# A change to a kernel

A Trainium2 kernel in Tile. Each change is traced through the code before it is run; then its result is given, and at the end why.

## The inputs

From the reference program:

~~~python
D_MODEL = 2048
BATCH = 1
SEQ = 512
DEPTH = 1
D_SSM = D_MODEL
SSM_HEAD_DIM = 64
N_SSM_HEADS = D_SSM // SSM_HEAD_DIM
SSM_GROUPS = 4
D_STATE = 128
CONV_WIDTH = 4
CONV_PAD = (2, 1)
CHUNK = 128
D_XBC = D_SSM + 2 * SSM_GROUPS * D_STATE
N_ATTN_HEADS = D_MODEL // 128
QK_NOPE_DIM = 128
QK_ROPE_DIM = 64
V_HEAD_DIM = 128
D_ATTN = N_ATTN_HEADS * V_HEAD_DIM
Q_LORA = 3 * D_MODEL // 8
KV_LORA = D_MODEL // 4
Q_BLOCK = 128
ROPE_THETA = 10000.0
EPS = 1e-6
D_IN = D_SSM + D_XBC + 2 * N_SSM_HEADS + Q_LORA + KV_LORA + QK_ROPE_DIM + D_ATTN + 2 * D_MODEL
kernel_name = "bidir_hybrid_ssd_mla_gated_merge"
_drawn_inputs = setup_inputs
def setup_inputs(seed: int = 0) -> dict:
    key = jax.random.key(seed)
    ks = jax.random.split(key, 24)
    f32 = jnp.float32
    def nrm(k, shape, fan_in):
        return jax.random.normal(k, shape, f32) * (fan_in ** -0.5)
    def gain(k, shape):
        return 1.0 + 0.02 * jax.random.normal(k, shape, f32)
    def a_log(k):
        return jnp.log(jax.random.uniform(k, (DEPTH, N_SSM_HEADS), f32, minval=1.0, maxval=16.0))
    def dt_bias(k):
        lo, hi = math.log(0.001), math.log(0.1)
        dt = jnp.exp(jax.random.uniform(k, (DEPTH, N_SSM_HEADS), f32) * (hi - lo) + lo)
        return dt + jnp.log(-jnp.expm1(-dt))
    x = jax.random.normal(ks[0], (BATCH, SEQ, D_MODEL), f32)
    offsets = jax.random.randint(ks[1], (BATCH, 1), 0, 4096, dtype=jnp.int32)
    positions = (jnp.arange(SEQ, dtype=jnp.int32)[None, :] + offsets).astype(jnp.int32)
    return {
        "x": x,
        "positions": positions,
        "norm_w": gain(ks[2], (DEPTH, D_MODEL)),
        "w_in": nrm(ks[3], (DEPTH, D_MODEL, D_IN), D_MODEL),
        "conv_w": nrm(ks[4], (DEPTH, CONV_WIDTH, D_XBC), CONV_WIDTH),
        "conv_b": 0.02 * jax.random.normal(ks[5], (DEPTH, D_XBC), f32),
        "a_log_fwd": a_log(ks[6]),
        "a_log_bwd": a_log(ks[7]),
        "dt_bias_fwd": dt_bias(ks[8]),
        "dt_bias_bwd": dt_bias(ks[9]),
        "d_skip": gain(ks[10], (DEPTH, N_SSM_HEADS)),
        "ssm_norm_w": gain(ks[11], (DEPTH, D_SSM)),
        "q_norm_w": gain(ks[12], (DEPTH, Q_LORA)),
        "w_uq": nrm(ks[13], (DEPTH, Q_LORA, N_ATTN_HEADS * (QK_NOPE_DIM + QK_ROPE_DIM)), Q_LORA),
        "kv_norm_w": gain(ks[14], (DEPTH, KV_LORA)),
        "w_ukv": nrm(ks[15], (DEPTH, KV_LORA, N_ATTN_HEADS * (QK_NOPE_DIM + V_HEAD_DIM)), KV_LORA),
        "w_proj_ssm": nrm(ks[16], (DEPTH, D_SSM, D_MODEL), D_SSM),
        "w_proj_attn": nrm(ks[17], (DEPTH, D_ATTN, D_MODEL), D_ATTN),
        "w_out": nrm(ks[18], (DEPTH, D_MODEL, D_MODEL), D_MODEL),
        "final_norm_w": gain(ks[19], (D_MODEL,)),
    }
def setup_inputs(seed=0):
    import zlib
    import numpy as np
    out = dict(_drawn_inputs(seed))
    spreads = {}
    factors = {'norm_w': 3.88,
     'conv_b': 29.896,
     'd_skip': 64.0,
     'ssm_norm_w': 49.088,
     'q_norm_w': 8.0,
     'w_uq': 2.819,
     'kv_norm_w': 8.0,
     'final_norm_w': 8.487}
    for name, (base, spread) in spreads.items():
        noise = np.random.default_rng([zlib.crc32(name.encode()), seed]).standard_normal(out[name].shape)
        drawn = base * np.exp(spread * noise) if base else spread * noise
        out[name] = __import__('jax').numpy.asarray(drawn.astype(out[name].dtype))
    for name, factor in factors.items():
        out[name] = (out[name] * factor).astype(out[name].dtype)
    return out
~~~

## The kernel

This version passes the check below. Parts that the changes do not touch are left out, as marked.

~~~python
import math
from collections import deque
import numpy as np
import concourse.bacc as bacc
import concourse.bass as bass
import concourse.tile as tile
from concourse import mybir
from concourse.bass_utils import run_bass_kernel_spmd
F32 = mybir.dt.float32
F32R = mybir.dt.float32r
I32 = mybir.dt.int32
AF = mybir.ActivationFunctionType
ALU = mybir.AluOpType
AX = mybir.AxisListType
P = 128
D = 2048
SEQ = 512
# ... lines 18 to 28 left out
C_SSM, C_XBC, C_DT, C_QA, C_KVA, C_KR, C_ZA, C_GS, C_GA = 0, 2048, 5120, 5184, 5952, 6464, 6528, 8576, 10624
# ... lines 30 to 34 left out
V_NORM, V_CW, V_CB, V_SN, V_QN, V_KN, V_DTB, V_ALOG = 0, 16, 112, 136, 152, 158, 162, 163
# ... lines 36 to 39 left out
def _split_const(v, bits):
    parts, rest = [], v
    for b in bits:
# ... lines 43 to 45 left out
        parts.append(part)
        rest -= part
    parts.append(float(np.float32(rest)))
    return parts
PI_PARTS = _split_const(TWO_PI, (11, 11))
MAGIC = 1.5 * 2.0 ** 23
AHEAD = 60
LOAD_AHEAD = 160
def build(tc, a):
# ... lines 55 to 57 left out
    def open_pool(name, bufs=1, side="left", **kw):
# ... lines 59 to 62 left out
    def close_pool(name):
        opened.pop(name).__exit__(None, None, None)
    manual = tc.manual_schedule(engines={mybir.EngineType.PE})
    manual.__enter__()
    cm_ps = tc.tile_pool(name="ps", bufs=1, space=bass.MemoryType.PSUM)
    ps = cm_ps.__enter__()
# ... lines 69 to 73 left out
    gp = open_pool("gp")
    wp = open_pool("wp")
# ... lines 76 to 85 left out
    xbc_d = [[scratch(f"xbc_d{g}_{i}") for i in range(6)] for g in range(GROUPS)]
    qkv_d = [scratch(f"qkv_d{i}") for i in range(10)]
    rq_d, rkv_d = scratch("rq_d"), scratch("rkv_d")
    zs_d, gs_d, ga_d, ms_d = ([[scratch(f"{n}{t}_{b}") for b in range(4)] for t in range(TT)]
# ... lines 90 to 92 left out
    h_d = {w: scratch(f"h_{w}", 2048) for w in ("x21", "S3")}
    OPS = ("x11", "x12", "x21", "x22", "S1", "S2", "S3", "S4")
    yn_d, o_d = ({w: scratch(f"{n}_{w}", 2048) for w in OPS} for n in ("yn", "o"))
# ... lines 96 to 105 left out
    def mm(n="mm"):
        return ps.tile([P, SEQ], F32, tag="mm", bufs=3, name=n)
    def pa(n="pa"):
        return ps.tile([P, SEQ], F32, tag="pa", bufs=2, name=n)
    def pb(n="pb"):
        return ps.tile([P, SEQ], F32, tag="pb", bufs=2, name=n)
    def pc(n="pc"):
        return ps.tile([P, SEQ], F32, tag="pc", bufs=1, name=n)
    ahead = [0]
    def wchunk(src, n):
        with tc.high_priority(offset=ahead[0]):
            raw = wp.tile([P, 1024], F32, tag="wraw", bufs=3, name="wraw")[:, :n]
            nc.sync.dma_start(raw, src)
            h = wp.tile([P, 1024], F32R, tag="wh", bufs=3, name="wh")[:, :n]
            l = wp.tile([P, 1024], F32R, tag="wl", bufs=3, name="wl")[:, :n]
            act.copy(h, raw)
            (dve if ahead[0] else pool).tensor_sub(l, raw, h.bitcast(F32))
        return h, l
    def mm3(out, wh, wl, xh, xl, start, stop):
        pe.matmul(out, wh, xh, start=start, stop=False)
        pe.matmul(out, wh, xl, start=False, stop=False)
        pe.matmul(out, wl, xh, start=False, stop=stop)
    def gemm(out, chunks, xh, xl):
        total = sum(c[2] for c in chunks)
        for src, k0, nk in chunks:
            h, l = wchunk(src, nk * P)
            for k in range(nk):
                mm3(out, h[:, k * P:(k + 1) * P], l[:, k * P:(k + 1) * P],
                    xh[:, k0 + k, :], xl[:, k0 + k, :], k0 + k == 0, k0 + k == total - 1)
# ... lines 135 to 153 left out
    for t in range(TT):
# ... lines 155 to 165 left out
        for i in range(2):
            cs = slice(i * D // 2, (i + 1) * D // 2)
            if t >= TT - 2 and i == 1:
                act.activation(xt[:, cs], xt[:, cs], AF.Copy, scale=r)
            else:
                dve.tensor_scalar_mul(xt[:, cs], xt[:, cs], r)
        xs_t.append(xt)
    tps = [mm(), mm(), mm(), pa(), pa(), pb(), pb(), pc()]
    def x_turn(k, t):
        pe.transpose(tps[k % 8][:, t * P:(t + 1) * P], xs_t[t][:, k * P:(k + 1) * P], ident)
    def x_out(k):
        nw = vec[:, V_NORM + k:V_NORM + k + 1]
        act.activation(h_h[:, k, :], tps[k % 8], AF.Copy, scale=nw)
# ... lines 179 to 185 left out
    for k in range(8):
        tps[k] = (mm, mm, mm, pa, pa, pb, pb, pc)[k]()
# ... lines 188 to 193 left out
    def in_gemm(tile_i, n="mm"):
        return gemm(mm(n), win(tile_i), h_h, h_l)
# ... lines 196 to 203 left out
    for _ in range(5):
# ... lines 205 to 208 left out
    ahead[0] = AHEAD
# ... lines 210 to 214 left out
    def dt_make(new):
# ... lines 216 to 220 left out
        tc.keep_in_program_order(act.activation(an, vec[0:64, V_ALOG:V_ALOG + 1], AF.Exp))
# ... lines 222 to 239 left out
    def dt_turn():
        tp = pb()
# ... lines 242 to 246 left out
    def dt_sums():
        sm = pa()
# ... lines 249 to 252 left out
        tot = pb()
# ... lines 254 to 257 left out
    def r_sum(sq, n, new):
        rp = pc("rp")
        pe.matmul(rp, ones, sq, start=True, stop=True)
        vv = new("vv")
        dve.tensor_scalar(vv, rp, 1.0 / n, EPS, ALU.mult, ALU.add)
        return small_rsqrt(vv, SEQ, new)
    class Fill:
        def __init__(self):
            self.q = deque()
            self.done = set()
        def add(self, key, gen):
            self.q.append((key, gen))
        def step(self):
            key, gen = self.q[0]
            try:
                return next(gen)
            except StopIteration:
                self.q.popleft()
# ... lines 276 to 283 stand in the diff
        def all(self):
            while self.q:
                self.step()
    def run(gen):
        for _ in gen:
            pass
    def gemm_steps(out, chunks, xh, xl):
        total = sum(c[2] for c in chunks)
        for src, k0, nk in chunks:
            h, l = wchunk(src, nk * P)
            for k in range(nk):
                mm3(out, h[:, k * P:(k + 1) * P], l[:, k * P:(k + 1) * P],
                    xh[:, k0 + k, :], xl[:, k0 + k, :], k0 + k == 0, k0 + k == total - 1)
                yield 3
    fill = Fill()
    def st(name):
        return gp.tile([P, SEQ], F32, tag="st", bufs=3, name=name)
    def conv_silu(pst, ch, o, new):
        w = lambda k: vec[:, V_CW + ch * CW + k:V_CW + ch * CW + k + 1]
        acc = new("cacc")
        act.activation(acc, pst, AF.Identity, bias=vec[:, V_CB + ch:V_CB + ch + 1], scale=w(2))
# ... lines 305 to 309 left out
    def xbc_gen(g, i, new):
        p_ = mm("xbc")
        yield from gemm_steps(p_, win(T_XBC + 6 * g + i), h_h, h_l)
        put(xbc_d[g][i], conv_silu(p_, (4 * g + i, 16 + g, 20 + g)[max(0, i - 3)], st("xbc"), new))
    def za_gen(i):
        p_ = mm("za")
        yield from gemm_steps(p_, win(T_ZA + i), h_h, h_l)
        g_ = st("za")
        act.activation(g_, p_, AF.Silu)
        put(za_d[i], g_)
    def qkv_gen(i, sq, new):
        p_ = mm("qkv")
        yield from gemm_steps(p_, win(T_QKV + i), h_h, h_l)
        g_ = st("qkv")
# ... lines 324 to 331 left out
    def split_into(hi_, lo_, raw, sign=1):
        if sign == 1:
            act.copy(hi_, raw)
            dve.tensor_sub(lo_, raw, hi_.bitcast(F32))
        else:
            act.activation(hi_, raw, AF.Copy, scale=-1.0)
            dve.scalar_tensor_tensor(lo_, raw, -1.0, hi_.bitcast(F32), ALU.mult, ALU.subtract)
    def view4(t):
        return t.rearrange("p (k t) -> p k t", k=4)
    def raw_load(src, q):
        t = wp.tile([P, 1024], F32, tag="wraw", bufs=3, name="xraw")
        nc.sync.dma_start(t, src[:, q * 1024:(q + 1) * 1024])
        return t
    class Ops:
        def __init__(self, src):
            self.src, self.raws, self.view = src, {}, {}
        def load(self, which):
            self.raws[which] = [raw_load(self.src[which], q) for q in range(2)]
        def split(self, which, op):
            for q, t in enumerate(self.raws.pop(which)):
                ks = slice(4 * q, 4 * q + 4)
                split_into(op[:, 0, ks], op[:, 1, ks], view4(t), -1 if which == "S2" else 1)
            self.view[which] = lambda s, j, i: op[:, s, j, i * P:(i + 1) * P]
    def w_load(t, w, cp, kh, cb, m):
        with tc.high_priority(offset=LOAD_AHEAD):
            nc.sync.dma_start(t, a[w][cp, kh, cb, m])
        return t
    def w_more(t, w, cp, kh, cb, m, ahead_=AHEAD):
        with tc.high_priority(offset=ahead_):
            pool.dma_start(t, a[w][cp, kh, cb, m], accum_op=ALU.add)
    def w_split(raw):
        with tc.high_priority(offset=AHEAD):
            h = wp.tile([P, 1024], F32R, tag="wh", bufs=3, name="wh")
            l = wp.tile([P, 1024], F32R, tag="wl", bufs=3, name="wl")
            split_into(h, l, raw)
        return h, l
    def w_tile(tag):
        with tc.high_priority(offset=LOAD_AHEAD):
            if tag == "w":
                return wp.tile([P, 1024], F32, tag="wraw", bufs=3, name="wraw")
            return cols.tile([P, 1024], F32, tag=tag, bufs=4, name=tag)
    def sum_tile(tag):
        if tag == "kk" or tag == "u" and kk:
            return kk.tile([P, SEQ], F32, tag="kk", bufs=2, name=tag)
        return part_.tile([P, SEQ], F32, tag=tag, bufs=2, name=tag)
    def evict(banks, tag):
        out = []
        with tc.high_priority(offset=AHEAD):
            for b in banks:
                out.append(sum_tile(tag))
                act.copy(out[-1], b)
        return out
    later = deque()
    def after(n, f):
        later.append([n, f])
    def product_done():
        for e in later:
# ... lines 389 to 401 stand in the diff
            if extra:
                extra(m, raw)
            if pre and m == 2:
                pre()
            for i in range(2):
                for jj in range(2):
                    j = 2 * m + jj
                    xh, xl = op(0, j, i), op(1, j, i)
                    wh, wl = (t[:, jj * 512:(jj + 1) * 512] for t in (h, l))
                    pe.matmul(bs[i], xh, wh, start=(j == 0), stop=False)
# ... lines 412 to 419 stand in the diff
        def __init__(self, w, ops, r, done, fetch=None, hooks=None):
            self.w, self.ops, self.r, self.done = w, ops, r, done
            self.fetch, self.hooks = fetch or (lambda t, b: None), hooks or {}
        def hook(self, cp, name):
            for f in self.hooks.get((cp, name), ()):
                f()
        def op(self, which):
            return self.ops.view[which]
        def pre(self, t0, b):
            return lambda: [self.fetch(t0 + i, b) for i in range(2)]
        def minus_r(self, out, x, y):
            (dve.tensor_sub if self.r == 1 else dve.tensor_add)(out, x, y)
        def r_sum(self, out, x, y):
            if self.r == 1:
                dve.tensor_add(out, x, y)
            else:
                dve.scalar_tensor_tensor(out, x, -1.0, y, ALU.mult, ALU.subtract)
        def first(self, cp, name):
            return product(name, self.op("x11"), lambda m: w_load(w_tile("w"), self.w, cp, 0, 0, m))
        def second(self, cp, p1, out, extra=None, name="P2"):
            C = yield from product(name, self.op("x12"), lambda m: w_load(w_tile("w"), self.w, cp, 1, 0, m), extra,
                                   self.pre(0, 2 * cp))
            for i in range(2):
                o = out(i)
                (dve.tensor_add if self.r == 1 else dve.tensor_sub)(o, p1[i], C[i])
                self.done(i, 2 * cp, o)
        def head(self):
            a = evict((yield from self.first(0, "P1")), "p1")
# ... lines 448 to 469 stand in the diff
                with tc.high_priority(offset=AHEAD):
                    dve.tensor_add(raw, raw, Y[m])
# ... lines 472 to 494 stand in the diff
            A = yield from product("P7", self.op("S3"), lambda m: Y[m], None, self.pre(2, 2 * cp + 1))
            for i in range(2):
                self.minus_r(p5[i], p5[i], A[i])
                self.done(2 + i, 2 * cp + 1, p5[i])
                dve.tensor_add(u[i], u[i], A[i])
            self.hook(cp, "P7")
            A = yield from product("P4", self.op("x22"), lambda m: X[m], None, self.pre(2, 2 * cp))
            for i in range(2):
                self.r_sum(u[i], u[i], A[i])
                self.done(2 + i, 2 * cp, u[i])
            self.hook(cp, "P4")
    h_ops = Ops(h_d)
# ... lines 507 to 509 left out
    s_op = {w: so.tile([P, 2, 8, 256], F32R, name=w) for w in ("S1", "S2", "S4")}
    def h_sums(q):
# ... lines 512 to 520 left out
        x21, x22 = whole("x21", 1, 0), whole("x22", 1, 1)
        put(h_d["x21"][:, cs], x21)
        dve.tensor_sub(x22, x21, x22)
        keep("S1", x22)
        x11 = whole("x11", 0, 0)
        s3 = sxq("s3")
        dve.tensor_sub(s3, x11, x21)
        put(h_d["S3"][:, cs], s3)
        dve.tensor_sub(x11, x22, x11)
        keep("S2", x11)
        x12 = whole("x12", 0, 1)
        dve.tensor_add(x12, x12, x11)
        keep("S4", x12)
    for i in range(6):
        run(xbc_gen(0, (4, 5, 0, 1, 2, 3)[i], sxt))
        if i in (1, 3):
            h_sums(i // 2)
    dt_make(sxd)
    close_pool("sx")
    def h_part(which, t0, q):
# ... lines 541 to 549 stand in the diff
        h_ops.view[w] = lambda s, j, i, k0=k0, t0=t0: (h_h, h_l)[s][:, k0 + j, t0 + i * P:t0 + (i + 1) * P]
    wx = open_pool("wx", reuse_waits="tile")
    cols = part_ = wx
    for tag, n, w in (("X", 4, 1024), ("p1", 2, SEQ), ("p5", 2, SEQ), ("u", 2, SEQ), ("pad", 2, SEQ), ("Y", 4, 1024)):
        for _ in range(n):
            wx.tile([P, w], F32, tag=tag, bufs=n, name=f"{tag}_place")
    kk = None
    def gate(f, dst):
        def done(t, b, o):
            act.activation(o, o, f)
            put(dst[t][b], o)
        return done
    def h_back():
        h_ops.raws["x21"] = []
        for q in range(2):
            t = w_tile("Y")
            nc.sync.dma_start(t, h_d["x21"][:, q * 1024:(q + 1) * 1024])
# ... lines 567 to 572 stand in the diff
            run(p_.pair(cp))
    close_pool("wx")
    close_pool("so")
    sp = open_pool("sp", reuse_waits="tile")
    scn = sp.tile([P, 2 * SEQ], F32, name="scn")
    act.dma_start(scn, a["scn"])
    scan_f, scan_b = scn[:, :SEQ], scn[:, SEQ:]
    dsk = sp.tile([P, P], F32, name="dsk")[:, :NH]
# ... lines 581 to 603 left out
    def add_fill(kind, n):
        for _ in range(n):
            if kind == "za":
                fill.add("za", za_gen(za_left.pop(0)))
            else:
                i = qkv_left.pop(0)
                fill.add("qkv", qkv_gen(i, sq_q if i < 6 else sq_kv, tmp2))
    def rsqrt1(v):
        return small_rsqrt(v, 1, lambda n: hi.tile([P, 1], F32, tag={"rt": "mx", "rr": "nm"}[n], bufs=4, name=n))
    def y_norm(c, g, y):
        z = st("z")
        nc.sync.dma_start(z, zs_d[c][g])
        dve.tensor_mul(y, y, z)
# ... lines 617 to 623 stand in the diff
            pe.transpose(tp[:, i * P:(i + 1) * P], y[:, i * P:(i + 1) * P], ident)
        for i in range(4):
            k = 4 * g + i
            act.activation(y[:, i * P:(i + 1) * P], tp[:, i * P:(i + 1) * P], AF.Copy,
                           scale=vec[:, V_SN + k:V_SN + k + 1] if g < 2 else vneg[:, k - 8:k - 7])
        d = yn_d[f"x{c // 2 + 1}{g // 2 + 1}"].rearrange("p (k t) -> p k t", k=8)
        put(d[:, 4 * (g % 2):4 * (g % 2) + 4, c % 2 * P:(c % 2 + 1) * P], y.rearrange("p (k t) -> p k t", k=4))
    turns = deque()
    def ssd_group(g):
# ... lines 633 to 641 left out
        def transposed(src):
            tp = pb()
# ... lines 644 to 651 left out
            def f():
                tp = transposed(xs)
                act.copy(xT[:, :, ct * P:(ct + 1) * P], tp.rearrange("p (c k) -> p c k", c=TT))
            return f
        if g:
            fill.until(("xbc", g))
        nc.sync.dma_start(BT, xbc_d[g][4])
        nc.sync.dma_start(CT, xbc_d[g][5])
        xss = []
        for ct in range(4):
            xss.append(tmp2("xs"))
            nc.sync.dma_start(xss[ct], xbc_d[g][ct])
        act.copy(c_h, CT)
        pool.tensor_sub(c_l, CT, c_h.bitcast(F32))
        if g + 1 < GROUPS:
            for i in range(6):
# ... lines 668 to 679 stand in the diff
            dt_sums()
        post_b()
        for ct in range(4):
            post_x(ct, xss[ct])()
        gap()
        yo = sw.tile([P, TT, SEQ], F32, tag="yo", name="yo")
        yoh = yo.rearrange("p c (h k) -> p c h k", h=HPG)
        S = [None, None]
# ... lines 688 to 695 left out
        def state(dd, c, xw):
            loc = pa("loc")
            mm3(loc, b_h[:, c, :], b_l[:, c, :], xw[0], xw[1], True, True)
            if S[dd] is None:
                S[dd] = sw.tile([P, HPG, 64], F32, tag=f"S{dd}", name=f"S{dd}")
                dve.tensor_copy(flat(S[dd]), loc)
            else:
                s_ = S[dd]
                dve.tensor_mul(s_, s_, bc_heads(dec[:, c, dd * NH + g * HPG:dd * NH + (g + 1) * HPG], 64))
                dve.tensor_add(flat(s_), flat(s_), loc)
# ... lines 706 to 710 left out
        def offdiag(dd, c, s_):
            off = pa("off")
            cs = slice(c * P, (c + 1) * P)
            mm3(off, c_h[:, cs], c_l[:, cs], s_[0], s_[1], True, True)
# ... lines 715 to 720 left out
        for i in range(3):
# ... lines 722 to 725 left out
            if turns:
                y_turn(*turns.popleft())
# ... lines 728 to 731 left out
        def cb_make(c):
            cs = slice(c * P, (c + 1) * P)
            cb = pb("cb")
# ... lines 735 to 740 left out
        def seg_make(c, q):
            h0 = g * HPG + q * 4
            sums = []
            for dd, mask in ((0, scan_f), (1, scan_b)):
# ... lines 745 to 747 left out
                sums.append(tmp2("sum"))
# ... lines 749 to 761 left out
        def diag(c, q, G):
            if q == 0:
                ybs[c] = pc("yb")
# ... lines 765 to 768 left out
            if q == 1:
# ... lines 770 to 772 left out
                turns.append((c, g, y))
        last = None
        for c in range(TT):
            cb_make(c)
            for q in range(2):
                G = seg_make(c, q)
                gap()
                if q == 0 and turns:
                    y_turn(*turns.popleft())
# ... lines 782 to 786 left out
        y_turn(*turns.popleft())
        diag(*last)
        if g == 2:
            put(rkv_d, r_sum(sq_kv, KL, tmp2))
        if g == 1:
            put(rq_d, r_sum(sq_q, QL, tmp2))
# ... lines 793 to 795 left out
    fill.run(60)
    y_turn(*turns.popleft())
# ... lines 798 to 810 left out
    def compressed(i0, n, r_d, vcol, xh, xl):
        R = aw.tile([P, SEQ], F32, tag="R", bufs=2, name="R")
        nc.sync.dma_start(R, r_d)
        for i in range(n):
            raw = aw.tile([P, SEQ], F32, tag="raw", bufs=6, name="raw")
            nc.sync.dma_start(raw, qkv_d[i0 + i])
            w = vec[:, vcol + i:vcol + i + 1]
            dve.scalar_tensor_tensor(raw, raw, w, R, ALU.mult, ALU.mult)
# ... lines 819 to 825 stand in the diff
    dve.tensor_copy(ang, posi)
    dve.tensor_scalar_mul(ang, ang, cst[:, K_INV:K_INV + 1])
    dve.tensor_scalar(nn, ang, 1.0 / TWO_PI, MAGIC, ALU.mult, ALU.add)
    dve.tensor_scalar(nn, nn, -MAGIC, None, ALU.add)
    dve.tensor_scalar(nh_, nn, 2.0 ** -11, MAGIC, ALU.mult, ALU.add)
    dve.tensor_scalar(nh_, nh_, -MAGIC, 2.0 ** 11, ALU.add, ALU.mult)
    dve.tensor_sub(nl_, nn, nh_)
    c1, c2, c3 = PI_PARTS
    for q_, c_ in ((nh_, c1), (nl_, c1), (nh_, c2), (nl_, c2), (nn, c3)):
        dve.scalar_tensor_tensor(ang, q_, -c_, ang, ALU.mult, ALU.add)
    def wrap(t):
        dve.tensor_scalar(nn, t, math.pi, -TWO_PI, ALU.is_gt, ALU.mult)
        dve.tensor_add(t, t, nn)
        dve.tensor_scalar(nn, t, -math.pi, TWO_PI, ALU.is_lt, ALU.mult)
# ... lines 840 to 850 stand in the diff
        act.dma_start(k2[qd * 32:(qd + 1) * 32, :], kr_d[32:64, :])
    dve.tensor_mul(o1, k1, cosT)
    dve.tensor_mul(kt, k2, sinT)
    dve.tensor_sub(o1, o1, kt)
    dve.tensor_mul(o2, k2, cosT)
    dve.tensor_mul(kt, k1, sinT)
    dve.tensor_add(o2, o2, kt)
    for qd in range(4):
        r_ = slice(qd * 32, (qd + 1) * 32)
        act.copy(kra[r_, :], (o1, o2)[qd % 2][r_, :])
    pool.memset(krb.bitcast(F32), 0.0)
    for qd in range(2):
        r_ = slice(qd * 32, (qd + 1) * 32)
        dve.tensor_sub(krb[r_, :], (o1, o2)[qd][r_, :], kra[r_, :].bitcast(F32))
    fill.all()
    ahead[0] = AHEAD
    close_pool("aw")
    close_pool("hp")
    at = open_pool("at", side="right", reuse_waits="tile")
    qrs, vs, qks = {}, {}, {}
    def at_t(name):
        return at.tile([P, SEQ], F32, tag="t", bufs=8, name=name)
    def rope_gen(hg):
        t1 = mm("t1")
        yield from gemm_steps(t1, [(a["wur"][hg, 0], 0, 6)], cq_h, cq_l)
# ... lines 876 to 878 left out
        yield None
        t2 = mm("t2")
        yield from gemm_steps(t2, [(a["wur"][hg, 1], 0, 6)], cq_h, cq_l)
        q2, qa = at_t("q2"), at_t("qa")
        dve.tensor_mul(qa, t2, sinT)
        dve.tensor_mul(q2, t2, cosT)
# ... lines 885 to 887 left out
        for j, s_ in enumerate((q1, q2)):
            act.copy(qr[:, j, :], s_)
            dve.tensor_sub(qr[:, 2 + j, :], s_, qr[:, j, :].bitcast(F32))
        qrs[hg] = qr
        yield None
    def v_gen(hg):
# ... lines 894 to 896 left out
        for i in range(2):
            wh, wl = wchunk(a["wv"][hg, i], 1024)
            for t2 in range(2):
                vp = mm("vp")
                for t in (2 * t2, 2 * t2 + 1):
                    o = vp[:, (t % 2) * 256:(t % 2 + 1) * 256]
                    tk = slice(t * P, (t + 1) * P)
                    for k in range(4):
                        s_ = slice(k * 256, (k + 1) * 256)
                        pe.matmul(o, ckv_h[:, k, tk], wh[:, s_], start=(k == 0), stop=False)
                        pe.matmul(o, ckv_h[:, k, tk], wl[:, s_], start=False, stop=False)
                        pe.matmul(o, ckv_l[:, k, tk], wh[:, s_], start=False, stop=(k == 3))
                        yield 1.5
                vv = vp.rearrange("p (t c) -> p t c", t=2)
                sl = (slice(None), slice(2 * t2, 2 * t2 + 2), slice(i * 256, (i + 1) * 256))
                act.copy(v_h[sl], vv)
                dve.tensor_sub(v_l[sl], vv, v_h[sl].bitcast(F32))
            yield None
    def qk_gen(hd):
        qp = mm("qp")
        yield from gemm_steps(qp, [(a["wun"][hd], 0, 6)], cq_h, cq_l)
# ... lines 918 to 920 left out
        kp = mm("kp")
        yield from gemm_steps(kp, [(a["wk"][hd], 0, 4)], ckv_h, ckv_l)
# ... lines 923 to 932 left out
    def chain(*gens):
        for g_ in gens:
            yield from g_
    def part(gen):
        for n in gen:
            if n is None:
                return
            yield n
    rv = chain(rope_gen(0), v_gen(0))
    for i in range(4):
        fill.add("rv", part(rv))
    fill.add(("qk", 0), qk_gen(0))
    for hd in range(1, AH):
        fill.add(("qk", hd), qk_gen(hd))
        if hd % 4 == 1 and hd < 12:
            rv = chain(rope_gen(hd // 4 + 1), v_gen(hd // 4 + 1))
        if hd < 12 and hd % 4:
            for _ in range(2 if hd % 4 == 3 else 1):
                fill.add(("rv", hd), part(rv))
    fill.until(("qk", 0))
    fill.run(15)
    heads = {}
    def scores(hd, t):
        qh, ql, kh, kl, stack, zt = qks[hd]
        tk = slice(t * P, (t + 1) * P)
        s = pa("s")
# ... lines 959 to 964 left out
        dve.tensor_reduce(mx, s, AX.X, ALU.max)
        dve.tensor_scalar_mul(nm, mx, -SCALE)
        pr = at_t("pr")
        act.activation(pr, s, AF.Exp, bias=nm, scale=SCALE, accum_out=sm_)
# ... lines 969 to 971 left out
    def trans(hd, t):
        tk = slice(t * P, (t + 1) * P)
        pt_h, pt_l, prs = heads[hd]
        tp = pb()
# ... lines 976 to 980 left out
    def pv(hd, bank=pc):
        pt_h, pt_l, _ = heads.pop(hd)
        v_h, v_l = vs[hd // 4]
        zt = qks.pop(hd)[5]
# ... lines 985 to 995 left out
    def sums(src, cs):
        def cp(d, s_):
            return lambda: pool.dma_start(src[d][:, cs], src[s_][:, cs])
        def add(d, s_):
            return lambda: pool.dma_start(src[d][:, cs], src[s_][:, cs], accum_op=ALU.add, max_dma_last_dim=2048)
        return [(cp("S3", "x11"), cp("S1", "x21")), (add("S3", "x21"), add("S1", "x22")), (cp("S2", "S3"),),
                (add("S2", "x22"),), (cp("S4", "S2"),), (add("S4", "x12"),)]
    for step in sums(yn_d, slice(0, 2048)):
        for f in step:
            f()
    xa = xb = None
    def slot(which):
        op_pool, tag, n = (xa, "opa", 2) if which in ("x11", "x12") else (xb, "opb", 5)
        return op_pool.tile([P, 2, 8, 256], F32R, tag=tag, bufs=n, name=f"{which}_")
    y_ops, o_ops = Ops(yn_d), Ops(o_d)
    def L(ops, w):
        return lambda: ops.load(w)
# ... lines 1013 to 1020 stand in the diff
        nc.sync.dma_start(fetched[t, b], ga_d[t][b])
        fetched["m", t, b] = sum_tile("ms")
        nc.sync.dma_start(fetched["m", t, b], ms_d[t][b])
    def done_ps(t, b, o):
        dve.tensor_mul(o, o, fetched.pop((t, b)))
        nc.sync.dma_start(ms_d[t][b], o)
    def done_pa(t, b, o):
        dve.tensor_mul(o, o, fetched.pop((t, b)))
        dve.tensor_add(o, o, fetched.pop(("m", t, b)))
        def turn():
# ... lines 1031 to 1033 left out
            if b < 2:
                o_ = st("turned")
# ... lines 1036 to 1041 left out
        after(1, turn)
    m_raw, mg = {}, {}
    def m_load(b):
        return lambda: m_raw.update({b: [raw_load(m_d[b], q) for q in range(2)]})
    def m_split(b):
        def f():
            t = mg[b] = xb.tile([P, 2, 4, SEQ], F32R, tag="opb", bufs=5, name="m")
            for q, r_ in enumerate(m_raw.pop(b)):
                split_into(t[:, 0, 2 * q:2 * q + 2], t[:, 1, 2 * q:2 * q + 2], r_.rearrange("p (k t) -> p k t", k=2))
# ... lines 1051 to 1057 stand in the diff
        for i in range(2):
            tt = 2 * len(big) + i
            act.dma_start(t[:, i], a["x"][tt * P:(tt + 1) * P, :])
        big.append(t)
# ... lines 1062 to 1073 stand in the diff
        (1, "P3"): [m_split(0), m_load(1)], (1, "P7"): [m_split(1)]})
    for hd in range(AH):
        pt_h = at.tile([P, TT, SEQ], F32R, tag="pt_h", bufs=2, name="pt_h")
        pt_l = at.tile([P, TT, SEQ], F32R, tag="pt_l", bufs=2, name="pt_l")
        heads[hd] = (pt_h, pt_l, {})
        fill.until(("qk", hd))
        unit = 3 if hd < 12 else 2 if hd < AH - 1 else 7
        early = unit if hd < AH - 1 else 0
        scores(hd, 0)
        if hd:
            fill.run(early)
            trans(hd - 1, 3)
        fill.run(2 * early)
        scores(hd, 1)
        fill.run(3 * early)
        if hd:
            pv(hd - 1)
        if hd == 12:
            for step in sums(o_d, slice(0, 1024)):
                for f in step:
# ... lines 1094 to 1096 left out
        fill.run(3 * unit)
        trans(hd, 1)
        fill.run(2 * unit)
        scores(hd, 3)
        fill.run(3 * unit)
        trans(hd, 2)
        fill.run(3 * unit)
        if hd == AH - 2:
            fill.all()
            close_pool("ap")
            xa = part_ = open_pool("xa", reuse_waits="tile")
            for w in ("x11", "x12"):
# ... lines 1109 to 1114 stand in the diff
    fill.run(24)
# ... lines 1116 to 1128 stand in the diff
    for cg in range(4):
        fw.append(xa.tile([P, SEQ], F32, tag=("p1", "p5")[cg // 2], bufs=2, name=f"fw{cg}"))
        act.dma_start(fw[cg], a["fnw"][:, cg * SEQ:(cg + 1) * SEQ].broadcast_to([P, SEQ]))
    ssf = few(16).rearrange("p (t b) -> p t b", t=TT)
    last_w = {}
    def xo(t, cg):
        return big[t // 2][:, t % 2, cg * SEQ:(cg + 1) * SEQ]
    def out_chunk(acc, t, kc, h, l, start, stop):
        tk = slice(t * P, (t + 1) * P)
        for k in range(2):
            kk_ = kc * 2 + k
            mh, ml = (mg[kk_ // 4][:, s_, kk_ % 4, tk] for s_ in range(2))
# ... lines 1141 to 1144 left out
    def w_out(cg, kc):
        return w_split(w_load(w_tile("w"), "wo", cg // 2, kc // 4, cg % 2, kc % 4))
    def out_add(cg, t, acc):
        o = xo(t, cg)
        dve.tensor_add(o, o, acc)
        scr = st("scr")
# ... lines 1151 to 1153 left out
    def last_load(i):
        raw = w_load(w_tile("w"), "wo", 1, i // 4, 1, i % 4)
        if i < 2:
            if i == 0:
                last_w["op"] = xb.tile([P, 2, 2, 1024], F32R, tag="opb", bufs=5, name="keep")
            h, l = (last_w["op"][:, i, s_] for s_ in range(2))
        else:
            h, l = (xb.tile([P, 1024], F32R, tag=tag, bufs=4, name="keep") for tag in "XY")
        split_into(h, l, raw)
        last_w[i] = (h, l)
    ORDER = (0, 1, 2, 3, 6, 7, 4, 5)
    for cg in range(3):
        accs = [pa("f"), pa("f"), pb("f"), pb("f")] if cg == 1 else [mm("f"), mm("f"), mm("f"), pc("f")]
        for n, kc in enumerate(ORDER):
            h, l = w_out(cg, kc)
# ... lines 1169 to 1175 stand in the diff
        for t in range(TT):
            out_add(cg, t, accs[t])
    def finish(t):
        v = few(1)
        dve.tensor_reduce(v, ssf[:, t, :], AX.X, ALU.add)
        dve.tensor_scalar(v, v, 1.0 / D, EPS, ALU.mult, ALU.add)
        r = rsqrt1(v)
        for cg in (3, 0, 1, 2):
# ... lines 1184 to 1188 left out
            else:
                act.activation(o, o, AF.Copy, scale=r)
# ... lines 1191 to 1193 left out
    for t, acc in enumerate([pa("f"), pa("f"), pb("f"), pb("f")]):
# ... lines 1195 to 1199 left out
    close_pool("xb")
    close_pool("xa")
    close_pool("kp_")
    close_pool("wp")
# ... lines 1204 to 1208 left out
def layout(inp):
    c = np.ascontiguousarray
    w = inp["w_in"][0]
    cols = [np.arange(C_DT, C_DT + 64), np.arange(C_KR, C_KR + 64)]
    for g in range(GROUPS):
        cols.append(np.arange(C_XBC + g * 512, C_XBC + (g + 1) * 512))
        cols.append(np.arange(C_XBC + D + g * P, C_XBC + D + (g + 1) * P))
        cols.append(np.arange(C_XBC + D + 512 + g * P, C_XBC + D + 512 + (g + 1) * P))
    cols.append(np.arange(C_QA, C_QA + QL))
    cols.append(np.arange(C_KVA, C_KVA + KL))
    cols.append(np.arange(C_ZA, C_ZA + D))
    wi = c(w[:, np.concatenate(cols)].reshape(2, 8, P, N_TILES, P).transpose(3, 0, 2, 1, 4))
# ... lines 1221 to 1240 left out
        np.eye(P, dtype=f), np.ones((P, P), f), (i[:, None] <= i).astype(f), (i[:, None] >= i).astype(f),
# ... lines 1242 to 1244 left out
    return {
# ... lines 1246 to 1248 left out
        "wps": blocks(inp["w_proj_ssm"][0]), "wpa": blocks(inp["w_proj_attn"][0]), "wo": blocks(inp["w_out"][0]),
# ... lines 1250 to 1261 left out
~~~

## The check

Each version is built for the chip and then run in the instruction-level simulator with its race detector on. The run must end, and the outputs must be finite and agree with the reference within bounds. A version can fail by a data race, a semaphore race, a deadlock, NaN or inf, wrong values, a read of memory that it has not written, or a refusal by the build. The simulator fills memory that was never written with NaN and refuses most reads of bytes that still belong to an earlier tile. Tile gives a tile its slot at its first write; tiles of one tag take their slots in the order in which the code first writes them, while other ready work may be reordered; a deadlock over slots is found when the kernel is built. The race detector takes semaphore waits and drains, with what follows from them, as order. Queue order serves between TensorE's matmuls and transposes, except in the row-tile case below; on another engine it does not order a compute instruction's write after an earlier compute instruction's read, whatever the distance. It also counts as data races, when nothing orders them, two engines on one PSUM bank and 32-partition quadrant, reads included; two matmuls from different row tiles of one tiling mode into one bank and quadrant; and two Pool instructions in which different Q7 cores both read or both write the same 16 partitions, the cores being counted from each operand's start partition. A wait on an engine's compute instruction covers its earlier compute instructions. Most reads of SBUF or PSUM bytes last written under another tensor's name are refused, padding included.

## Change 1, to the kernel above

~~~diff
--- before.py
+++ after.py
@@ -276,8 +276,10 @@
                 self.done.add(key)
                 return 0
         def run(self, n):
-            while n > 0 and self.q:
-                n -= self.step()
+            got = 0
+            while n > got and self.q:
+                got += self.step()
+            return got
         def until(self, key):
             while key not in self.done:
                 self.step()
@@ -389,13 +391,13 @@
             e[0] -= 1
         while later and later[0][0] <= 0:
             later.popleft()[1]()
-    SETS = {"P1": (mm, mm), "P5": (pb, pb), "P6": (pa, pa), "P2": (mm, pc), "P3": (mm, mm), "P7": (pb, pb),
-            "P4": (mm, pc), "P1b": (pa, pa), "P2b": (mm, mm)}
-    before_ = deque(["P1", "P1"])
+    SETS = ((mm, mm), (mm, pc), (pa, pa), (pb, pb))
+    used = deque([0, 0, 3], maxlen=3)
     def turn_bank(i):
-        return SETS[before_[0]][i]("turn")
+        return SETS[used[1]][i]("turn")
     def product(name, op, chunk, extra=None, pre=None):
-        bs = [b(name) for b in SETS[name]]
+        used.append((used[-1] + 1) % 4)
+        bs = [b(name) for b in SETS[used[-1]]]
         for m in range(4):
             raw = chunk(m)
             h, l = w_split(raw)
@@ -412,8 +414,6 @@
                     pe.matmul(bs[i], xh, wl, start=False, stop=False)
                     pe.matmul(bs[i], xl, wh, start=False, stop=(j == 7))
             yield 12
-        before_.append(name)
-        before_.popleft()
         product_done()
         return bs
     class Strassen:
@@ -448,22 +448,63 @@
             yield from self.second(0, a, lambda i: sum_tile("p5"))
             b = evict((yield from self.first(1, "P1b")), "kk")
             self.p1 = (a, b)
-            yield from self.second(1, b, lambda i: sum_tile("p5"), None, "P2b")
-        def pair(self, cp, headed=False):
+        def head_end(self):
+            return self.second(1, self.p1[1], lambda i: sum_tile("ms"), None, "P2b")
+        def late(self, cp, between=None):
+            w, p1, X, Y = self.w, self.p1[cp], [], []
+            def c3(m):
+                Y.append(w_load(w_tile("Y"), w, cp, 1, 1, m))
+                X.append(w_load(w_tile("X"), w, cp, 0, 0, m))
+                return Y[m]
+            def t2(m, raw):
+                with tc.high_priority(offset=AHEAD):
+                    dve.tensor_add(X[m], X[m], raw)
+                Y[m] = w_load(w_tile("Y"), w, cp, 0, 0, m)
+                w_more(Y[m], w, cp, 0, 1, m)
+            def t4(m, raw):
+                r_ = w_load(w_tile("w"), w, cp, 1, 0, m)
+                with tc.high_priority(offset=AHEAD):
+                    dve.tensor_add(X[m], X[m], r_)
+            b3 = evict((yield from product("P3", self.op("S4"), c3, lambda m, raw: w_more(raw, w, cp, 0, 1, m))), "p5")
+            self.hook(cp, "P3")
+            if between:
+                yield from between()
+                self.hook(cp, "P2b")
+            b7 = evict((yield from product("P7", self.op("S3"), lambda m: Y[m], t2)), "ms")
+            self.hook(cp, "P7")
+            A = yield from product("P6", self.op("S2"), lambda m: X[m], t4, self.pre(2, 2 * cp))
+            for i in range(2):
+                dve.tensor_add(p1[i], p1[i], A[i])
+                dve.tensor_add(b7[i], b7[i], p1[i])
+                self.minus_r(b3[i], b3[i], p1[i])
+            self.hook(cp, "P6")
+            A = yield from product("P4", self.op("x22"), lambda m: X[m])
+            for i in range(2):
+                self.r_sum(p1[i], b7[i], A[i])
+                self.done(2 + i, 2 * cp, p1[i])
+            self.hook(cp, "P4")
+            def both():
+                self.pre(0, 2 * cp + 1)()
+                room = wp.tile([P, 1024], F32, tag="wraw", bufs=3, name="gates")
+                for i in range(2):
+                    self.fetch(2 + i, 2 * cp + 1, room[:, i * SEQ:(i + 1) * SEQ])
+            A = yield from product("P5", self.op("S1"), lambda m: Y[m], None, both)
+            for i in range(2):
+                self.r_sum(b3[i], b3[i], A[i])
+                self.done(i, 2 * cp + 1, b3[i])
+            for i in range(2):
+                self.minus_r(b7[i], A[i], b7[i])
+                self.done(2 + i, 2 * cp + 1, b7[i])
+            self.hook(cp, "P5")
+        def pair(self, cp):
             w = self.w
             X, Y = [], []
-            if not headed:
-                def c1(m):
-                    X.append(w_load(w_tile("X"), w, cp, 0, 0, m))
-                    return X[m]
-                p1 = evict((yield from product("P1", self.op("x11"), c1, lambda m, raw: w_more(raw, w, cp, 0, 1, m))), "p1")
-                self.hook(cp, "P1")
-            else:
-                p1 = self.p1[cp]
+            def c1(m):
+                X.append(w_load(w_tile("X"), w, cp, 0, 0, m))
+                return X[m]
+            p1 = evict((yield from product("P1", self.op("x11"), c1, lambda m, raw: w_more(raw, w, cp, 0, 1, m))), "p1")
+            self.hook(cp, "P1")
             def c5(m):
-                if headed:
-                    X.append(w_load(w_tile("X"), w, cp, 0, 0, m))
-                    w_more(X[m], w, cp, 0, 1, m, LOAD_AHEAD)
                 Y.append(w_load(w_tile("Y"), w, cp, 1, 1, m))
                 return X[m]
             def t2(m, raw):
@@ -472,23 +513,20 @@
             def t4(m, raw):
                 with tc.high_priority(offset=AHEAD):
                     dve.tensor_add(X[m], X[m], raw)
-            def t4_alone(m, raw):
-                t4(m, w_load(w_tile("w"), w, cp, 1, 0, m))
             p5 = evict((yield from product("P5", self.op("S1"), c5, t2)), "p5")
             self.hook(cp, "P5")
-            A = yield from product("P6", self.op("S2"), lambda m: X[m], t4_alone if headed else None)
-            u = p1 if headed else [sum_tile("u") for _ in range(2)]
+            A = yield from product("P6", self.op("S2"), lambda m: X[m])
+            u = [sum_tile("u") for _ in range(2)]
             for i in range(2):
                 dve.tensor_add(u[i], p1[i], A[i])
                 self.minus_r(p5[i], p5[i], u[i])
             self.hook(cp, "P6")
-            if not headed:
-                yield from self.second(cp, p1, lambda i: p1[i], t4)
-                self.hook(cp, "P2")
+            yield from self.second(cp, p1, lambda i: p1[i], t4)
+            self.hook(cp, "P2")
             B = yield from product("P3", self.op("S4"), lambda m: Y[m], lambda m, raw: w_more(raw, w, cp, 0, 1, m),
                                    self.pre(0, 2 * cp + 1))
             for i in range(2):
-                o = sum_tile("ms" if headed else "p1")
+                o = sum_tile("p1")
                 self.r_sum(o, p5[i], B[i])
                 self.done(i, 2 * cp + 1, o)
             self.hook(cp, "P3")
@@ -541,9 +579,6 @@
         t = h_ops.raws[which][q]
         h, l = part_of(1, 0, q)
         split_into(h, l, view4(t))
-    h_ops.load("S3")
-    for q in range(2):
-        h_part("S3", 256, q)
     for w in s_op:
         h_ops.view[w] = lambda s, j, i, w=w: s_op[w][:, s, j, i * P:(i + 1) * P]
     for w, k0, t0 in (("x11", 0, 0), ("x12", 8, 0), ("x22", 8, 256), ("S3", 0, 256)):
@@ -567,6 +602,8 @@
             h_ops.raws["x21"].append(t)
     gates = [Strassen(*g_) for g_ in (("wz", h_ops, 1, gate(AF.Silu, zs_d)), ("wgs", h_ops, 1, gate(AF.Sigmoid, gs_d)),
                                       ("wga", h_ops, 1, gate(AF.Sigmoid, ga_d)))]
+    gates[0].hooks = {(0, "P1"): [lambda: h_ops.load("S3")],
+                      (0, "P5"): [lambda: [h_part("S3", 256, q) for q in range(2)]]}
     gates[2].hooks = {(1, "P7"): [h_back, lambda: [h_part("x21", 256, q) for q in range(2)]]}
     for p_ in gates:
         for cp in range(2):
@@ -617,7 +654,7 @@
         s_ = ssz[:, 4 * c + g:4 * c + g + 1]
         act.activation(z, y, AF.Square, accum_out=s_)
         dve.tensor_scalar(s_, s_, 1.0 / 512, EPS, ALU.mult, ALU.add)
-        dve.tensor_scalar_mul(y, y, rsqrt1(s_))
+        act.activation(y, y, AF.Copy, scale=rsqrt1(s_))
     def y_turn(c, g, y):
         tp = pb("turn")
         for i in range(4):
@@ -668,12 +705,12 @@
                 fill.add(("xbc", g + 1) if i == 5 else "xbc", xbc_gen(g + 1, i, tmp2))
         for kind, n in ((("qkv", 4),), (("qkv", 4),), (("qkv", 2), ("za", 1)), (("za", 10),))[g]:
             add_fill(kind, n)
-        left = [(10 * 48, 10 * 48, 9 * 48, 10 * 48)[g], 18]
+        total = (10 * 48, 10 * 48, 9 * 48, 10 * 48)[g]
+        shares = [0.7] * 2 + [0.8] * 6 + [1.25] * 10
+        left = [0, total * 1.0 / sum(shares)]
         def gap():
-            n = left[0] // left[1]
-            left[0] -= n
-            left[1] -= 1
-            fill.run(n)
+            left[0] += shares.pop(0) * left[1]
+            left[0] -= fill.run(left[0])
         gap()
         if g == 0:
             dt_turn()
@@ -819,7 +856,9 @@
             act.copy(xh[:, i, :], raw)
             dve.tensor_sub(xl[:, i, :], raw, xh[:, i, :].bitcast(F32))
     compressed(0, 6, rq_d, V_QN, cq_h, cq_l)
+    fill.run(48)
     compressed(6, 4, rkv_d, V_KN, ckv_h, ckv_l)
+    fill.run(36)
     posi = aw.tile([P, SEQ], I32, tag="a", bufs=6, name="posi")
     act.dma_start(posi, a["pos"].broadcast_to([P, SEQ]))
     ang, ang2, nn, nh_, nl_ = (aw.tile([P, SEQ], F32, tag="a", bufs=6, name=n) for n in ("ang", "ang2", "nn", "nh_", "nl_"))
@@ -840,11 +879,13 @@
         dve.tensor_add(t, t, nn)
         lim = float(np.nextafter(np.float32(math.pi), np.float32(0)))
         dve.tensor_scalar(t, t, lim, -lim, ALU.min, ALU.max)
+    fill.run(36)
     dve.tensor_scalar(ang2, ang, math.pi / 2, None, ALU.add)
     wrap(ang)
     act.activation(sinT, ang, AF.Sin)
     wrap(ang2)
     act.activation(cosT, ang2, AF.Sin)
+    fill.run(48)
     k1, k2, o1, o2, kt = (aw.tile([P, SEQ], F32, tag="a", bufs=6, name=n) for n in ("k1", "k2", "o1", "o2", "kt"))
     for qd in range(4):
         act.dma_start(k1[qd * 32:(qd + 1) * 32, :], kr_d[0:32, :])
@@ -1013,8 +1054,8 @@
     def C(ops, w):
         return lambda: ops.split(w, slot(w))
     fetched = {}
-    def fetch_ps(t, b):
-        fetched[t, b] = st("gate")
+    def fetch_ps(t, b, room=None):
+        fetched[t, b] = st("gate") if room is None else room
         nc.sync.dma_start(fetched[t, b], gs_d[t][b])
     def fetch_pa(t, b):
         fetched[t, b] = st("gate")
@@ -1051,7 +1092,7 @@
         return f
     o_half = sums(o_d, slice(1024, 2048))
     def o_sums(n):
-        return lambda: [f() for f in o_half[n]]
+        return lambda: [tc.keep_in_program_order(f()) for f in o_half[n]]
     big = []
     def residual():
         t = xa.tile([P, 2, D], F32, tag="opa", bufs=2, name="big")
@@ -1062,12 +1103,12 @@
     def m_room(b):
         mg[b] = xb.tile([P, 2, 4, SEQ], F32R, tag="opb", bufs=5, name="m")
     wps = Strassen("wps", y_ops, -1, done_ps, fetch_ps, {
-        (0, "P5"): [C(y_ops, "S4"), L(y_ops, "S3"), o_sums(0)], (0, "P6"): [C(y_ops, "S3"), L(y_ops, "x22"), o_sums(1)],
-        (0, "P3"): [C(y_ops, "x22"), L(o_ops, "x11"), o_sums(2)],
-        (0, "P7"): [C(o_ops, "x11"), L(o_ops, "x12"), o_sums(3)], (0, "P4"): [C(o_ops, "x12"), o_sums(4)],
-        (1, "P5"): [L(o_ops, "S1"), o_sums(5)], (1, "P6"): [C(o_ops, "S1"), L(o_ops, "S2")],
-        (1, "P3"): [C(o_ops, "S2"), L(o_ops, "S4")], (1, "P7"): [C(o_ops, "S4"), L(o_ops, "S3")],
-        (1, "P4"): [C(o_ops, "S3"), L(o_ops, "x22")]})
+        (0, "P3"): [L(y_ops, "S2"), C(y_ops, "S2")], (0, "P2b"): [L(y_ops, "x22"), C(y_ops, "x22")],
+        (0, "P7"): [L(y_ops, "S1"), C(y_ops, "S1"), o_sums(0)], (0, "P6"): [L(o_ops, "x11"), o_sums(1)],
+        (0, "P4"): [C(o_ops, "x11"), L(o_ops, "x12"), o_sums(2)], (0, "P5"): [C(o_ops, "x12"), o_sums(3)],
+        (1, "P3"): [L(o_ops, "S1"), o_sums(4)], (1, "P7"): [C(o_ops, "S1"), L(o_ops, "S2"), o_sums(5)],
+        (1, "P6"): [C(o_ops, "S2"), L(o_ops, "S4")], (1, "P4"): [C(o_ops, "S4"), L(o_ops, "S3")],
+        (1, "P5"): [C(o_ops, "S3"), L(o_ops, "x22")]})
     wpa = Strassen("wpa", o_ops, -1, done_pa, fetch_pa, {
         (0, "P1"): [C(o_ops, "x22")],
         (1, "P1"): [residual], (1, "P6"): [lambda: m_room(2), lambda: m_room(3)], (1, "P2"): [residual, m_load(0)],
@@ -1109,6 +1150,7 @@
                 y_ops.load(w)
                 y_ops.split(w, slot(w))
             kk = kp_
+            used.extend([0, 0, 3])
             fill.add("head", wps.head())
     fill.run(12)
     trans(AH - 1, 3)
@@ -1116,13 +1158,16 @@
     pv(AH - 1, pb)
     close_pool("at")
     xb = cols = open_pool("xb", side="right", reuse_waits="tile")
-    for w in ("S1", "S2"):
-        y_ops.load(w)
-        y_ops.split(w, slot(w))
-    L(y_ops, "S4")()
+    xb.tile([P, 2, 8, 256], F32R, tag="opb", bufs=5, name="place")
+    for w in ("S4", "S3"):
+        y_ops.raws[w] = [cols.tile([P, 1024], F32, tag="X", bufs=4, name="xraw") for q in range(2)]
+        for q in range(2):
+            nc.sync.dma_start(y_ops.raws[w][q], yn_d[w][:, q * 1024:(q + 1) * 1024])
+    C(y_ops, "S4")()
     fill.all()
-    run(wps.pair(0, True))
-    run(wps.pair(1, True))
+    C(y_ops, "S3")()
+    run(wps.late(0, wps.head_end))
+    run(wps.late(1))
     run(wpa.pair(0))
     run(wpa.pair(1))
     fw = []
@@ -1169,7 +1214,6 @@
             for t in range(TT):
                 out_chunk(accs[t], t, kc, h, l, n == 0, n == 7)
             if cg == 0 and n == 1:
-                before_[0] = "P5"
                 product_done()
             if cg == 2 and n < 6:
                 last_load(n)
~~~

### Trace

1. The hunks in order.
 - `Fill.run` counts upward and returns `got`.
 - PSUM sets become a four-entry ring, `used`.
 - `product` appends to the ring at its start.
 - The head loses its last product, which becomes `head_end` (tag `ms`). `late` is new (tags `p5`, `ms`, `X`, `Y`, `wraw`, `st`), and `pair` loses `headed`.
 - The `S3` load and split for the gates move into hooks.
 - `y_norm` scales on ScalarE.
 - `gap` gets float shares.
 - Four `fill.run` calls enter the `aw` phase.
 - `fetch_ps` takes a `room`.
 - `o_sums` keeps program order.
 - The `wps` hooks are rearranged.
 - `used` is reset before the head.
 - `xb` gets a `place` tile, and S4 and S3 raws go into tag `X`.
 - `before_[0] = "P5"` goes.

2. `Fill.run` and `gap`. Does the pacing leave a reader ahead of its generator? Shares sum to 1.4 + 4.8 + 12.5 = 18.7 over 18 entries, and the old counter also allowed exactly 18 gaps, so `pop(0)` does not run dry. Each `run(left[0])` returns at least its argument while work is queued, so a group does about its 480 units (432 for g = 2). `put(rq_d, r_sum(sq_q...))` at g = 1 needs qkv 0 to 5. Group 0 queues six xbc and qkv 0 to 3; group 1 queues six xbc and qkv 4 to 7, so qkv 5 is its eighth of ten items. `rkv_d` at g = 2 needs qkv 9, the eighth of nine items, with a `za` behind it. A StopIteration pending at a group's edge affects only the last item. Both sums have their inputs, and `fill.until(("xbc", g))` covers the xbc reads.

3. The `aw` runs advance the remaining queue before `fill.all()`. `close_pool("hp")` still follows `fill.all()`. The queued work uses `mm`, `st` and `wp` tags, not the six `a` slots. The qkv tiles that `compressed` reads came from group 2 or before.

4. Ring indices. After `used.extend([0, 0, 3])` the head runs P1 = 0, P2 = 1, P1b = 2: (mm,mm), (mm,pc), (pa,pa), the same as the old named sets. `late(0)` takes 3,0,1,2,3,0 and `late(1)` 1,2,3,0,1. `wpa` takes 2,3,0,1,2,3,0 and then 1,2,3,0,1,2,3. Each product's banks are evicted or consumed in code before the next product's code, so a set of three mm slots plus pc, or two pa, or two pb, never waits on a later reader.

5. Does `turn_bank` take a bank with an unread result? A turn queued after product p runs in `product_done` of p+1, where `used` = [p-1, p, p+1], so `used[1]` is p's set, already read. The tightest case is p = (mm,mm), p+1 = (mm,pc): p+1 holds one of three mm slots, and the turn needs the other two. In the output phase `used` ends [1,2,3], so the turn takes pa, while `accs` for cg 0 are mm, mm, mm, pc. No conflict, and the next cg's pa tiles come after the turn's reads.

6. Do the weights in `late` match the old ones? `product` splits before it calls `extra`. P3 uses Y = w11, then `w_more` makes Y = w11+w01, P7's old weight. `t2` makes X = w00+w11+w01, P6's old weight, then replaces `Y[m]` by w00+w01, P5's old weight. `t4` adds w10 after P6's split, giving P4's. `lambda m: Y[m]` runs before `t2` replaces that entry.

7. Sums with r = -1, where `minus_r` adds and `r_sum` gives -x-y. Old: u = P1+P6; outputs -(P5+u)-P3, P5+u+P7, -(u+P7)-P4. New: p1 = u, b7 = P7+u, b3 = P3+u; outputs -b7-P4, -b3-P5, P5+b7. Equal. `second` writes into new `ms` tiles and leaves `self.p1[1]` intact for `late(1)`. All 16 `ms_d` blocks are stored: (0..1, 0) by the head, (0..1, 2) by `head_end`, (2..3, 2cp) by P4, (0..3, 2cp+1) by P5.

8. Operands. Each DVE instruction here has at most one PSUM input (`A[i]`), which the Trainium skill's PSUM page allows; two would read the second as zeros. ScalarE's `AF.Copy` with a [P,1] scale is a legal pointer operand.

9. Slots. `wraw` has three: does any point need four? From (0,P6) x11's two raws are held through P4, which uses no `wraw`. x12's two raws plus `gates` make three in P5. In `late(1)`, S2's two raws are held during P6 while `r_` rotates through the third slot. S4 is held over P4; S3 plus `gates` makes three in P5. `st` has three: P6 fetches two, which `done` frees after P4 before P5 fetches two more. `ms`: the two `head_end` tiles are stored before b7 takes slots. `p5`: the head's pair was stored too.

10. `opb` has five: S4, S3, S2, x22, S1 of y. o's S1 is split at (1,P7), after S4's last use in (1,P3). S2 at (1,P6) follows S3's last use in P7; S4 and S3 come later still, after S2's and x22's. `opa`: o's x11 is split at (0,P4), and y's x11 and x12 were last used in P1b and P2b. The `place` tile is never written, so it holds no slot. Tag `X`'s four raws are split before or at the start of `late`, so `c3`'s X loads can get slots.

11. Each operand precedes its product: S4 before P3, S3 before P7, S2 hooked at P3 before P6, x22 at P2b before P4, S1 at P7 before P5.

12. `o_sums`. S1 is finished by steps 0 and 1 (at (0,P7), (0,P6)) before its load at (1,P3). S2 needs steps 2 and 3, done by (0,P5), before (1,P7). S4 needs 4 and 5, issued by (1,P7), before (1,P6). The DMAs go through Tile's dependencies. How `keep_in_program_order` treats a DMA is not printed; elsewhere it takes an instruction in the same way.

13. Gates' `S3`: loaded after P1, split after P5, first read in P7 of cp 0. Between load and split P5 uses X and Y only, so no `wraw` is needed. The view stays valid until `h_back`.

14. Nothing found. The riskiest new access is P5's gate `room` in the third `wraw` slot beside two held operand raws; the count of three in step 9 closes it, as `late`'s P5 chunks are Y tiles. Left over is the scheduler's handling of the pinned DMAs. The forecast is that the version passes.

Verdict before the run: it passes the check (chance of passing: 82 in 100).

### Result

The version passed the check.

## Why change 1 passed

A near version deadlocked:

~~~text
DeadlockException: Deadlock detected!
Tile gate_13237 (needed by I-13238, InstDMACopy from kernel.py::1060) is waiting for a slot of tag 'st' of pool 'gp' (bufs=3); all of that tag's slots are held by gate_12925, gate_12927, gate_13235.
Tile pb_12912 (needed by I-12913, InstMatmult from kernel.py::1019) is waiting for a slot of tag 'pb' (without tag= or offset=, a tile's tag is its name) of pool 'ps' (bufs=2); all of that tag's slots are held by P2_12874, P2_12875.
[cut]
~~~

From that version to this one:

~~~diff
--- before.py
+++ after.py
@@ -393,10 +393,9 @@
             later.popleft()[1]()
     SETS = ((mm, mm), (mm, pc), (pa, pa), (pb, pb))
-    used = deque([0, 0, 3])
+    used = deque([0, 0, 3], maxlen=3)
     def turn_bank(i):
         return SETS[used[1]][i]("turn")
     def product(name, op, chunk, extra=None, pre=None):
         used.append((used[-1] + 1) % 4)
-        used.popleft()
         bs = [b(name) for b in SETS[used[-1]]]
         for m in range(4):
@@ -1152,4 +1151,5 @@
                 y_ops.split(w, slot(w))
             kk = kp_
+            used.extend([0, 0, 3])
             fill.add("head", wps.head())
     fill.run(12)
~~~

The ring in `product` is shared, so `head` inherits whatever position the gates leave. Three gates of two `pair` calls with seven products make 42 appends; from 3 the last index becomes (3 + 42) % 4 = 1. Without a reset, head P1 would take set 2, `(pa, pa)`, and P2 set 3, `(pb, pb)`.

Head is a Fill generator: each product yields between chunks, and `scores` (pa) and `trans` (pb) are coded between those yields. TensorE is under `manual_schedule`, so a `trans` transpose coded in the middle of P2 must go before P2's remaining matmuls, yet both pb slots stay with P2 until its results are consumed.

The near version's message shows this: `pb_12912` waits while "P2_12874, P2_12875" hold tag pb. That `pb_12912` comes from `trans` is likely, since `tp = pb()` has no other name there; the `st` wait on the gates is likely a consequence.

`used.extend([0, 0, 3])` makes P1 `(mm, mm)`, P2 `(mm, pc)` and P1b `(pa, pa)`, as the replaced named sets did. `pv(hd - 1)` takes pc before head starts, and `pv(AH - 1, pb)` avoids it. `maxlen=3` lets the extend replace the old entries, so `used[1]` stays the previous product. The rule, slots held until the last reader and TensorE in code order, comes from the code and the message.

On a chip. No chip run of this version is shown, and a pass in the simulator leaves that open.

The trace in hindsight. Step 4 decided it: it applied the reset and found the head's sets equal to the old ones; its ring indices recount correctly.

Its reason is false: "Each product's banks are evicted or consumed in code before the next product's code, so a set ... never waits on a later reader". Attention code runs between one product's own yields. The near version meets the same premise, yet P2 in pb deadlocked. No step computed where 42 gate products leave the ring, or set the head's banks against `scores`, `trans` and `pv`.

The pass settles step 12's doubt over pinned DMAs for this run. Step 14 ranked the `wraw` count as riskiest, while the near version broke over PSUM banks.

To carry over. When named bank sets become a rotating ring, compute the ring's position at entry to every generator that is interleaved with other PSUM users, and compare its banks with the tags those users take between its yields.
